# S5 input projection produced channel-major and regrouped through DRAM scratch, with retuned background pacing and GLU PSUM use

A Trainium2 kernel in Tile, reviewed for correctness before it was run.

## The reference

~~~python
import math
import jax, jax.numpy as jnp
from jax import lax
import numpy as np
D_MODEL = 1024
BATCH = 1
SEQ = 1024
DEPTH = 2
N_MIXERS = 2
N_MLA = (DEPTH + 1) // 2
N_SSM = DEPTH // 2
MLA_HEADS = 8
QK_NOPE = 128
QK_ROPE = 64
V_DIM = 128
Q_LORA = 256
KV_LORA = 128
ROPE_THETA = 10000.0
Q_BLOCK = 128
SSM_WIDTH = D_MODEL
GROUP_CH = 16
N_GROUPS = SSM_WIDTH // GROUP_CH
STATE = 64
DT_MIN = 0.001
DT_MAX = 0.1
D_FF = 4 * D_MODEL
ALPHA = (2 * DEPTH) ** 0.25
BETA = (8 * DEPTH) ** -0.25
LN_EPS = 1e-5
RMS_EPS = 1e-6
kernel_name = "hybrid_mla_s5_deepnorm_adaln"
def layer_norm(x, g, b):
    xf = x.astype(jnp.float32)
    mu = jnp.mean(xf, axis=-1, keepdims=True)
    var = jnp.mean(jnp.square(xf - mu), axis=-1, keepdims=True)
    y = (xf - mu) * lax.rsqrt(var + LN_EPS) * g.astype(jnp.float32) + b.astype(jnp.float32)
    return y.astype(x.dtype)
def rms_norm(x, g):
    xf = x.astype(jnp.float32)
    y = xf * lax.rsqrt(jnp.mean(jnp.square(xf), axis=-1, keepdims=True) + RMS_EPS) * g.astype(jnp.float32)
    return y.astype(x.dtype)
def rope_tables(positions):
    inv_freq = ROPE_THETA ** (-jnp.arange(0, QK_ROPE, 2, dtype=jnp.float32) / QK_ROPE)
    ang = positions.astype(jnp.float32)[..., None] * inv_freq
    return jnp.cos(ang), jnp.sin(ang)
def apply_rope(x, cos, sin):
    xf = x.astype(jnp.float32)
    x1, x2 = jnp.split(xf, 2, axis=-1)
    return jnp.concatenate([x1 * cos - x2 * sin, x1 * sin + x2 * cos], axis=-1).astype(x.dtype)
def mla_mixer(h, cos, sin, w_in, q_norm, w_qb, kv_norm, w_kvb, w_o):
    B, L, _ = h.shape
    z = h @ w_in
    cq = rms_norm(z[..., :Q_LORA], q_norm)
    ckv = rms_norm(z[..., Q_LORA:Q_LORA + KV_LORA], kv_norm)
    k_pe = apply_rope(z[..., Q_LORA + KV_LORA:], cos, sin)
    q = (cq @ w_qb).reshape(B, L, MLA_HEADS, QK_NOPE + QK_ROPE)
    q_nope = q[..., :QK_NOPE]
    q_pe = apply_rope(q[..., QK_NOPE:], cos[:, :, None, :], sin[:, :, None, :])
    kv = (ckv @ w_kvb).reshape(B, L, MLA_HEADS, QK_NOPE + V_DIM)
    k_nope = kv[..., :QK_NOPE]
    v = kv[..., QK_NOPE:]
    scale = 1.0 / math.sqrt(QK_NOPE + QK_ROPE)
    nb = L // Q_BLOCK
    qn_b = q_nope.reshape(B, nb, Q_BLOCK, MLA_HEADS, QK_NOPE).transpose(1, 0, 2, 3, 4)
    qp_b = q_pe.reshape(B, nb, Q_BLOCK, MLA_HEADS, QK_ROPE).transpose(1, 0, 2, 3, 4)
    k_idx = jnp.arange(L)
    def attend(args):
        qn, qp, start = args
        s = (jnp.einsum('bqhd,bkhd->bhqk', qn, k_nope)
             + jnp.einsum('bqhr,bkr->bhqk', qp, k_pe)).astype(jnp.float32) * scale
        q_idx = start + jnp.arange(Q_BLOCK)
        causal = k_idx[None, :] <= q_idx[:, None]
        s = jnp.where(causal, s, jnp.float32(-1e30))
        p = jax.nn.softmax(s, axis=-1).astype(v.dtype)
        return jnp.einsum('bhqk,bkhd->bqhd', p, v)
    o = lax.map(attend, (qn_b, qp_b, jnp.arange(nb) * Q_BLOCK))
    o = o.transpose(1, 0, 2, 3, 4).reshape(B, L, MLA_HEADS * V_DIM)
    return o @ w_o
def s5_mixer(h, w_in, log_dt, a_re, a_im, b_re, b_im, c_re, c_im, d_skip, w_glu, b_glu, w_out):
    B, L, _ = h.shape
    u = h @ w_in
    u32 = u.astype(jnp.float32).reshape(B, L, N_GROUPS, GROUP_CH)
    lr = a_re.astype(jnp.float32)
    li = a_im.astype(jnp.float32)
    dt = jnp.exp(log_dt.astype(jnp.float32))[:, None]
    mag = jnp.exp(lr * dt)
    ab_re = mag * jnp.cos(li * dt)
    ab_im = mag * jnp.sin(li * dt)
    den = lr * lr + li * li
    nr = ab_re - 1.0
    coef_re = ((nr * lr + ab_im * li) / den)[..., None]
    coef_im = ((ab_im * lr - nr * li) / den)[..., None]
    br = b_re.astype(jnp.float32)
    bi = b_im.astype(jnp.float32)
    bb_re = coef_re * br - coef_im * bi
    bb_im = coef_re * bi + coef_im * br
    bu_re = jnp.einsum('blgc,gpc->blgp', u32, bb_re)
    bu_im = jnp.einsum('blgc,gpc->blgp', u32, bb_im)
    a_re_t = jnp.broadcast_to(ab_re, (1, L, N_GROUPS, STATE))
    a_im_t = jnp.broadcast_to(ab_im, (1, L, N_GROUPS, STATE))
    def combine(e1, e2):
        a1r, a1i, b1r, b1i = e1
        a2r, a2i, b2r, b2i = e2
        return (a2r * a1r - a2i * a1i,
                a2r * a1i + a2i * a1r,
                a2r * b1r - a2i * b1i + b2r,
                a2r * b1i + a2i * b1r + b2i)
    _, _, xr, xi = lax.associative_scan(combine, (a_re_t, a_im_t, bu_re, bu_im), axis=1)
    y = (jnp.einsum('blgp,gcp->blgc', xr, c_re.astype(jnp.float32))
         - jnp.einsum('blgp,gcp->blgc', xi, c_im.astype(jnp.float32)))
    y = y + d_skip.astype(jnp.float32).reshape(N_GROUPS, GROUP_CH) * u32
    y = y.reshape(B, L, SSM_WIDTH).astype(h.dtype)
    g = jax.nn.gelu(y)
    z = g * jax.nn.sigmoid(g @ w_glu + b_glu)
    return z @ w_out
def sq_relu_mlp(h, w1, b1, w2, b2):
    a = jax.nn.relu(h @ w1 + b1)
    return (a * a) @ w2 + b2
def modulation(cs, w, b):
    m = cs @ w + b
    shift, scale, gate = jnp.split(m, 3, axis=-1)
    return shift[:, None, :], scale[:, None, :], gate[:, None, :]
def setup_inputs(seed: int = 0) -> dict:
    key = jax.random.key(seed)
    ks = iter(jax.random.split(key, 40))
    f32 = jnp.float32
    nrm = lambda shape, s: jax.random.normal(next(ks), shape, f32) * s
    D = D_MODEL
    x = jax.random.normal(next(ks), (BATCH, SEQ, D), f32)
    c = jax.random.normal(next(ks), (BATCH, D), f32)
    offs = jax.random.randint(next(ks), (BATCH, 1), 0, 1024, dtype=jnp.int32)
    positions = offs + jnp.arange(SEQ, dtype=jnp.int32)[None, :]
    mla_w_in = nrm((N_MLA, D, Q_LORA + KV_LORA + QK_ROPE), D ** -0.5)
    mla_q_norm = 1.0 + nrm((N_MLA, Q_LORA), 0.02)
    mla_w_qb = nrm((N_MLA, Q_LORA, MLA_HEADS * (QK_NOPE + QK_ROPE)), Q_LORA ** -0.5)
    mla_kv_norm = 1.0 + nrm((N_MLA, KV_LORA), 0.02)
    mla_w_kvb = nrm((N_MLA, KV_LORA, MLA_HEADS * (QK_NOPE + V_DIM)), KV_LORA ** -0.5)
    mla_w_o = nrm((N_MLA, MLA_HEADS * V_DIM, D), BETA * (MLA_HEADS * V_DIM) ** -0.5)
    ssm_w_in = nrm((N_SSM, D, SSM_WIDTH), D ** -0.5)
    ssm_log_dt = jax.random.uniform(next(ks), (N_SSM, N_GROUPS), f32,
                                    math.log(DT_MIN), math.log(DT_MAX))
    n_idx = jnp.arange(STATE, dtype=f32)
    ssm_a_re = -0.5 + nrm((N_SSM, N_GROUPS, STATE), 0.01)
    ssm_a_im = math.pi * n_idx + nrm((N_SSM, N_GROUPS, STATE), 0.01)
    ssm_b_re = nrm((N_SSM, N_GROUPS, STATE, GROUP_CH), (2 * GROUP_CH) ** -0.5)
    ssm_b_im = nrm((N_SSM, N_GROUPS, STATE, GROUP_CH), (2 * GROUP_CH) ** -0.5)
    ssm_c_re = nrm((N_SSM, N_GROUPS, GROUP_CH, STATE), (2 * STATE) ** -0.5)
    ssm_c_im = nrm((N_SSM, N_GROUPS, GROUP_CH, STATE), (2 * STATE) ** -0.5)
    ssm_d = nrm((N_SSM, SSM_WIDTH), 1.0)
    ssm_w_glu = nrm((N_SSM, SSM_WIDTH, SSM_WIDTH), SSM_WIDTH ** -0.5)
    ssm_b_glu = nrm((N_SSM, SSM_WIDTH), 0.01)
    ssm_w_out = nrm((N_SSM, SSM_WIDTH, D), BETA * SSM_WIDTH ** -0.5)
    mlp_w1 = nrm((DEPTH, D, D_FF), D ** -0.5)
    mlp_b1 = nrm((DEPTH, D_FF), 0.01)
    mlp_w2 = nrm((DEPTH, D_FF, D), BETA * D_FF ** -0.5)
    mlp_b2 = nrm((DEPTH, D), 0.01)
    mod_mix_w = nrm((DEPTH, D, 3 * D), 0.2 * D ** -0.5)
    mod_mix_b = nrm((DEPTH, 3 * D), 0.01)
    mod_ffn_w = nrm((DEPTH, D, 3 * D), 0.2 * D ** -0.5)
    mod_ffn_b = nrm((DEPTH, 3 * D), 0.01)
    ln_mix_g = 1.0 + nrm((DEPTH, D), 0.02)
    ln_mix_b = nrm((DEPTH, D), 0.01)
    ln_ffn_g = 1.0 + nrm((DEPTH, D), 0.02)
    ln_ffn_b = nrm((DEPTH, D), 0.01)
    return {"x": x, "c": c, "positions": positions,
            "mla_w_in": mla_w_in, "mla_q_norm": mla_q_norm, "mla_w_qb": mla_w_qb,
            "mla_kv_norm": mla_kv_norm, "mla_w_kvb": mla_w_kvb, "mla_w_o": mla_w_o,
            "ssm_w_in": ssm_w_in, "ssm_log_dt": ssm_log_dt, "ssm_a_re": ssm_a_re,
            "ssm_a_im": ssm_a_im, "ssm_b_re": ssm_b_re, "ssm_b_im": ssm_b_im,
            "ssm_c_re": ssm_c_re, "ssm_c_im": ssm_c_im, "ssm_d": ssm_d,
            "ssm_w_glu": ssm_w_glu, "ssm_b_glu": ssm_b_glu, "ssm_w_out": ssm_w_out,
            "mlp_w1": mlp_w1, "mlp_b1": mlp_b1, "mlp_w2": mlp_w2, "mlp_b2": mlp_b2,
            "mod_mix_w": mod_mix_w, "mod_mix_b": mod_mix_b,
            "mod_ffn_w": mod_ffn_w, "mod_ffn_b": mod_ffn_b,
            "ln_mix_g": ln_mix_g, "ln_mix_b": ln_mix_b,
            "ln_ffn_g": ln_ffn_g, "ln_ffn_b": ln_ffn_b}
def reference(x, c, positions,
              mla_w_in, mla_q_norm, mla_w_qb, mla_kv_norm, mla_w_kvb, mla_w_o,
              ssm_w_in, ssm_log_dt, ssm_a_re, ssm_a_im, ssm_b_re, ssm_b_im,
              ssm_c_re, ssm_c_im, ssm_d, ssm_w_glu, ssm_b_glu, ssm_w_out,
              mlp_w1, mlp_b1, mlp_w2, mlp_b2,
              mod_mix_w, mod_mix_b, mod_ffn_w, mod_ffn_b,
              ln_mix_g, ln_mix_b, ln_ffn_g, ln_ffn_b):
    cs = jax.nn.silu(c)
    cos, sin = rope_tables(positions)
    for i in range(DEPTH):
        shift, scale, gate = modulation(cs, mod_mix_w[i], mod_mix_b[i])
        h = x * (1.0 + scale) + shift
        j = i // N_MIXERS
        if i % N_MIXERS == 0:
            y = mla_mixer(h, cos, sin, mla_w_in[j], mla_q_norm[j], mla_w_qb[j],
                          mla_kv_norm[j], mla_w_kvb[j], mla_w_o[j])
        else:
            y = s5_mixer(h, ssm_w_in[j], ssm_log_dt[j], ssm_a_re[j], ssm_a_im[j],
                         ssm_b_re[j], ssm_b_im[j], ssm_c_re[j], ssm_c_im[j], ssm_d[j],
                         ssm_w_glu[j], ssm_b_glu[j], ssm_w_out[j])
        x = layer_norm(ALPHA * x + (1.0 + gate) * y, ln_mix_g[i], ln_mix_b[i])
        shift, scale, gate = modulation(cs, mod_ffn_w[i], mod_ffn_b[i])
        h = x * (1.0 + scale) + shift
        y = sq_relu_mlp(h, mlp_w1[i], mlp_b1[i], mlp_w2[i], mlp_b2[i])
        x = layer_norm(ALPHA * x + (1.0 + gate) * y, ln_ffn_g[i], ln_ffn_b[i])
    return x
_drawn_inputs = setup_inputs
def setup_inputs(seed=0):
    import zlib
    import numpy as np
    out = dict(_drawn_inputs(seed))
    spreads = {}
    factors = {'mla_q_norm': 8.0,
     'mla_kv_norm': 8.0,
     'ssm_log_dt': 58.768,
     'ssm_a_re': 64.0,
     'ssm_a_im': 52.32,
     'ssm_b_re': 64.0,
     'ssm_b_im': 64.0,
     'ssm_c_re': 64.0,
     'ssm_c_im': 64.0,
     'ssm_b_glu': 64.0,
     'mlp_b1': 8.0,
     'mlp_b2': 6.098,
     'mod_mix_b': 8.0,
     'mod_ffn_b': 5.077,
     'ln_mix_b': 3.629,
     'ln_ffn_b': 3.715}
    for name, (base, spread) in spreads.items():
        noise = np.random.default_rng([zlib.crc32(name.encode()), seed]).standard_normal(out[name].shape)
        drawn = base * np.exp(spread * noise) if base else spread * noise
        out[name] = __import__('jax').numpy.asarray(drawn.astype(out[name].dtype))
    for name, factor in factors.items():
        out[name] = (out[name] * factor).astype(out[name].dtype)
    return out
~~~

## The kernel before

This version passed the check below.

Parts that the change does not touch are left out, as marked.

~~~python
import math
from contextlib import ExitStack
import concourse.bass as bass
import concourse.tile as tile
from concourse import mybir
from concourse._compat import with_exitstack
from concourse.masks import make_identity
F32 = mybir.dt.float32
F32R = mybir.dt.float32r
I32 = mybir.dt.int32
AF = mybir.ActivationFunctionType
ALU = mybir.AluOpType
AX = mybir.AxisListType
SEQ = 1024
D = 1024
HEADS = 8
NOPE = 128
ROPE = 64
QL = 256
KVL = 128
FF = 4096
NG = 64
GC = 16
NS = 64
T = 8
ALPHA = 4.0 ** 0.25
LN_EPS = 1e-5
RMS_EPS = 1e-6
SM_SCALE = 1.0 / math.sqrt(NOPE + ROPE)
MAGIC = 12582912.0
NEG = -1e30
INV_FREQ = [10000.0 ** (-(2.0 * i) / ROPE) for i in range(ROPE // 2)]
# ... lines 33 to 45 left out
):
    nc = tc.nc
    V, S, P, PE, SY = nc.vector, nc.scalar, nc.gpsimd, nc.tensor, nc.sync
    PSUM = bass.MemoryType.PSUM
    DRAM = bass.MemoryType.DRAM
    def pool(name, bufs=1, side="left", space=None):
        kw = dict(name=name, bufs=bufs, reuse_waits="tile")
        if space is not None:
            kw["space"] = space
        else:
            kw["side"] = side
        return tc.alloc_tile_pool(**kw)
# ... lines 58 to 60 left out
    def f32(ap):
        return ap.bitcast(F32)
    def split(hi, lo, src, eng=None):
        S.activation(hi, src, AF.Copy)
        (eng or V).tensor_tensor(lo, src, f32(hi), ALU.subtract)
    def mm3(ps, lh, ll, rh, rl, start, stop):
        PE.matmul(ps, lh, rh, start=start, stop=False)
        PE.matmul(ps, lh, rl, start=False, stop=False)
        PE.matmul(ps, ll, rh, start=False, stop=stop)
    cst = pool("cst")
    ident = cst.tile([128, 128], F32, name="ident")
    make_identity(nc, ident)
    ones = cst.tile([128, 128], F32, name="ones")
    P.memset(ones, 1.0)
    cmask = cst.tile([128, 128], F32, name="cmask")
# ... lines 76 to 78 left out
    vt1 = cst.tile([128, 128], F32, name="vt1")
    vt2 = cst.tile([128, 128], F32, name="vt2")
    csT = cst.tile([128, 8], F32, name="csT")
    sc1 = cst.tile([128, 2, 8], F32, name="sc1")
    acol = cst.tile([128, 3, 8], F32, name="acol")
    bcol = cst.tile([128, 3, 8], F32, name="bcol")
    ssr = cst.tile([128, 9, NG], F32, name="ssr")
    sgn = cst.tile([128, 1], F32, name="sgn")
    nsgn = cst.tile([128, 1], F32, name="nsgn")
    cst.tile([128, 48], F32, name="pad")
# ... lines 89 to 95 left out
    VC = 96
    VQN = 104
    VKN = 106
    VGLU = 107
# ... lines 100 to 122 left out
    def vexp(wp, dst, src, n, pre):
        xx = wp.tile([128, n], F32, name=pre + "x")
        kk = wp.tile([128, n], F32, name=pre + "k")
        pp = wp.tile([128, n], F32, name=pre + "p")
        ee = wp.tile([128, n], I32, name=pre + "e")
# ... lines 128 to 140 left out
    def sincos(wp, co, si, th, n, pre, pool_eng=False):
        k = wp.tile([128, n], F32, name=pre + "k")
        r = wp.tile([128, n], F32, name=pre + "r")
        z = wp.tile([128, n], F32, name=pre + "z")
        s = wp.tile([128, n], F32, name=pre + "s")
        q = wp.tile([128, n], F32, name=pre + "q")
        m = wp.tile([128, n], F32, name=pre + "m")
        E = P if pool_eng else V
        w = wp.tile([128, n], F32, name=pre + "w") if pool_eng else None
# ... lines 150 to 209 left out
    def tr4():
        return pt_.tile([128, 512], F32, tag="tr", name="tr4")
    v0 = f1.tile([32, 128], F32, name="v0")
# ... lines 213 to 218 left out
    def load_x(t):
        xq.append(xq_p.tile([128, 1024], F32, tag="xq", name="xq"))
        SY.dma_start(xq[t], xrows[t])
    def load_mod(m, half, part):
        if part == 0:
            wm[m, half] = fw.tile([128, 8, 512], F32, tag="wm", name="wm")
# ... lines 225 to 231 left out
    def load_win(k):
        wraw.append(fr.tile([128, 448], F32, tag="wraw", name="wraw"))
# ... lines 234 to 252 left out
    posI = f1.tile([128, 8], I32, name="posI")
# ... lines 254 to 256 left out
    cb = f1.tile([128, 32], F32, name="cb")
    V.tensor_copy(cb, ps[:, 0:32])
    V.tensor_scalar(cb[:, 16:24], ps[:, 16:24], 1.0, None, ALU.add)
    cneg = f1.tile([128, 8], F32, name="cneg")
    ce = f1.tile([128, 8], F32, name="ce")
# ... lines 262 to 266 left out
    pcol = pzB.tile([128, 512], F32, tag="z", name="pcol")
    def xT_of(t):
        hi = hp_.tile([128, 8, 128], F32R, tag="xh", name="xh", bufs=5)
        lo = hp_.tile([128, 8, 128], F32R, tag="xl", name="xl", bufs=5)
# ... lines 271 to 278 left out
    def mod_cols(m, half, cols):
# ... lines 280 to 282 left out
        acc = [f1.tile([128, 512], F32, tag="macc", name="macc", bufs=3)[:, 0:n] for _ in range(nc_)]
# ... lines 284 to 298 left out
    def scaled(k):
        hi, lo = (hp_.tile([128, 448], F32R, tag=g, name=g, bufs=8) for g in ("wh", "wl"))
# ... lines 301 to 311 left out
    def z_mm(t, k):
        if k == 0:
            zt[t] = pzA.tile([128, 512], F32, tag="z", name="zt")
        mm3(zt[t][:, 0:448], xT[t][0][:, k], xT[t][1][:, k], *wk[k], k == 0, k == 7)
    sw = f1.tile([128, 448], F32, name="sw")
    swb = f0.tile([128, 448], F32, name="swb")
# ... lines 318 to 335 left out
    vv = fr.tile([128, 448], F32, tag="wraw", name="vv")
# ... lines 337 to 349 left out
    cosT = f0.tile([128, 8, 32], F32, name="cosT")
    sinT = f0.tile([128, 8, 32], F32, name="sinT")
    pos_f = f1.tile([128, 8], F32, name="pos_f")
    inv = f1.tile([128, 32], F32, name="inv")
    for i in range(32):
        P.memset(inv[:, i:i + 1], INV_FREQ[i])
    ang = f1.tile([128, 8, 32], F32, name="ang")
# ... lines 357 to 360 left out
    rp1 = f0.tile([128, 8, 2, 2, 32], F32, name="rp1")
    rp2 = f0.tile([128, 8, 2, 2, 32], F32, name="rp2")
# ... lines 363 to 366 left out
    def latents(ts):
        n = len(ts)
        t0 = ts[0]
        ss = f0.tile([128, 4, 2], F32, tag="ss", name="ss", bufs=2)
        for i, t in enumerate(ts):
            z = zn[t]
            V.tensor_tensor(z[:, 0:448], z[:, 0:448] if t < 4 else zt[t][:, 0:448], swb, ALU.add)
            junk = f0.tile([128, 256], F32, tag="junk", name="junk")
            S.activation(junk, z[:, 0:256], AF.Square, accum_out=ss[:, i, 0:1])
            junk = f0.tile([128, 256], F32, tag="junk", name="junk")
# ... lines 377 to 379 left out
        ry = f0.tile([128, 4, 2], F32, tag="ry", name="ry", bufs=2)
        rt = f0.tile([128, 8], F32, tag="rt", name="rt", bufs=2)
        ri = f0.tile([128, 8], I32, tag="ri", name="ri", bufs=2)
        rsqrt(ss[:, 0:n].rearrange(fl), ry[:, 0:n].rearrange(fl), rt[:, 0:2 * n], ri[:, 0:2 * n])
        for i, t in enumerate(ts):
# ... lines 385 to 388 left out
            t1 = f0.tile([128, 2, 32], F32, tag="t1", name="t1", bufs=2)
            t2 = f0.tile([128, 2, 32], F32, tag="t2", name="t2", bufs=2)
# ... lines 391 to 396 left out
    for t in range(8):
        zn[t] = f0.tile([128, 512], F32, tag="zn", name="zn", bufs=8)
# ... lines 399 to 414 left out
    cqh = mp.tile([128, 2, 1024], F32R, name="cqh")
    cql = mp.tile([128, 2, 1024], F32R, name="cql")
    ckh = mp.tile([128, 1024], F32R, name="ckh")
    ckl = mp.tile([128, 1024], F32R, name="ckl")
    rC = mp.tile([128, 1024], F32, name="rC")
    rS = mp.tile([128, 1024], F32, name="rS")
    ap1 = pool("ap1")
    mk = pool("mk")
    kE = mk.tile([128, 1024], F32R, name="kE")
    kO = mk.tile([128, 1024], F32R, name="kO")
# ... lines 425 to 447 left out
    z4 = lambda: pzA.tile([128, 512], F32, tag="z", name="z4")
# ... lines 449 to 452 left out
    grow = cst.tile([128, 1024], F32, name="grow0")
    gffn = cst.tile([128, 1024], F32, name="gffn")
# ... lines 455 to 518 left out
    shs = [cst.tile([128, 2, 8], F32, name=f"shs{n}") for n in range(3)]
# ... lines 520 to 535 left out
    pj = lambda: ps_j.tile([128, 512], F32, tag="pj", name="pj")
    hv = Halves([bg_p.tile([128, 1024], F32, name=f"mb{i}") for i in range(2)])
# ... lines 538 to 540 left out
    W = {}
    def load_pair(hp):
        rq = ap1.tile([128, 2, 384], F32, tag="rq", name="rq")
# ... lines 544 to 546 left out
        rk = ap1.tile([128, 512], F32, tag="rk", name="rk")
        SY.dma_start(rk, mla_w_kvb[0][:, hp * 512:(hp + 1) * 512])
        qh = ap1.tile([128, 2, 384], F32R, tag="wqh", name="wqh")
        ql = ap1.tile([128, 2, 384], F32R, tag="wql", name="wql")
        kh = ap1.tile([128, 512], F32R, tag="wkh", name="wkh")
        kl = ap1.tile([128, 512], F32R, tag="wkl", name="wkl")
# ... lines 553 to 555 left out
    Q, K_, ST, VV = {}, {}, {}, {}
    def evac_split(ps, tag, bufs, ap_):
        h = ap_.tile([128, 512], F32R, tag=tag + "h", name=tag + "h", bufs=bufs)
        l = ap_.tile([128, 512], F32R, tag=tag + "l", name=tag + "l", bufs=bufs)
# ... lines 560 to 562 left out
    def qpe(hp, I):
# ... lines 564 to 570 left out
        qr = ap1.tile([128, 512], F32, tag="qr", name="qr", bufs=1)
        qs = ap1.tile([128, 512], F32, tag="qs", name="qs", bufs=1)
# ... lines 573 to 579 left out
        e = ap2.tile([128, 512], F32R, tag="stE", name="stE", bufs=3)
        o = ap2.tile([128, 512], F32R, tag="stO", name="stO", bufs=3)
# ... lines 582 to 616 left out
    PT = {}
    def score(h, i):
        I = i // 4
        w = (i + 1) * 128
        ps = ps_s[i % 2].tile([128, 1024], F32, tag="s", name="s")
# ... lines 622 to 624 left out
        for cc in range((w + 511) // 512):
# ... lines 626 to 632 left out
            ksl = slice(512 * cc, 512 * cc + n)
            PE.matmul(o, st[:, qsl], ks[:, ksl], start=False, stop=False)
            PE.matmul(o, st[:, qsl], kx[:, ksl], start=False, stop=True)
        d = ps[:, i * 128:i * 128 + 128]
        V.tensor_tensor(d, d, cmask, ALU.add)
        mx = ap3.tile([128, 4], F32, tag="mx", name="mx", bufs=4)
        V.reduce_max(mx[:, 0:1], ps[:, 0:w], axis=AX.X)
        V.tensor_scalar(mx[:, 1:2], mx[:, 0:1], -SM_SCALE, None, ALU.mult)
        p = ap3.tile([128, w], F32, tag=f"p{i}", name="p", bufs=1)
# ... lines 642 to 645 left out
        else:
            S.activation(p, p, AF.Copy, scale=mx[:, 3:4])
        PT[h, i] = p
    def pv(h, I):
        hp, hh = divmod(h, 2)
        o = ps_o.tile([128, 512], F32, tag="o", name="o")
        nk = 4 * I + 4
        for kt in range(nk):
            j0 = max(kt - 4 * I, 0)
            tp = tr4()
            for j in range(j0, 4):
                PE.transpose(tp[:, j * 128:j * 128 + 128], PT[h, 4 * I + j][:, kt * 128:kt * 128 + 128], ident)
            ph = ap3.tile([128, 512], F32R, tag="ph", name="ph", bufs=5)
            pl_ = ap3.tile([128, 512], F32R, tag="pl", name="pl", bufs=5)
            c0 = j0 * 128
            S.activation(ph[:, c0:512], tp[:, c0:512], AF.Copy)
            V.tensor_tensor(pl_[:, c0:512], tp[:, c0:512], f32(ph[:, c0:512]), ALU.subtract)
            if j0 == 3:
# ... lines 664 to 666 left out
            vh, vl = VV[hp, kt // 2]
            vsl = slice((kt % 2) * 256 + hh * 128, (kt % 2) * 256 + hh * 128 + 128)
            mm3(o[:, c0:512], vh[:, vsl], vl[:, vsl], ph[:, c0:512], pl_[:, c0:512], kt == 0, kt == nk - 1)
            yield
        S.activation(oT[I][:, h], o, AF.Copy)
    units = [(h, I) for h in range(8) for I in range(2)]
    tiles = [(h, 4 * I + i) for h, I in units for i in range(4)]
# ... lines 674 to 680 left out
    f0.release()
    pa1 = pool("pa1", bufs=2, side="right")
    oT = [pa1.tile([128, 8, 512], F32, tag="pa", name="oT") for _ in range(2)]
    qpe(0, 1)
    step(proj(*units[1]), 100)
    for n, (h, I) in enumerate(units):
# ... lines 687 to 700 left out
        step(pr, 100)
        if n + 3 < len(units) and units[n + 3][0] % 2 == 0:
            qpe(units[n + 3][0] // 2, units[n + 3][1])
        step(bg, 2)
    step(bg, 100)
    for I in range(2):
        tap(f"oT{I}", oT[I])
    for p_ in (*ps_s[::-1], ps_o, ps_j, pt_, bg_p, ap3, ap2, mk, ap1, mp):
        p_.release()
    xp = pool("xp", bufs=8, side="right")
    X = [xp.tile([128, 1024], F32, tag="X", name="X") for t in range(8)]
    pa2 = pool("pa2", bufs=2, side="right")
# ... lines 713 to 715 left out
    def pa_tiles(shape, dt, name):
        return [p_.tile(shape, dt, tag="pa", name=name) for p_ in (pa2, pa2, pa1, pa1)]
    def mm_half():
        return psM.tile([128, 512], F32, tag="mm", name="mm")
    def mm_tile():
        return [mm_half() for _ in range(2)]
    def accumulate(t, ps):
        for h in range(2):
            xh = X[t][:, h * 512:h * 512 + 512]
            V.tensor_tensor(xh, xh, ps[h], ALU.add)
    def tr_tile():
        return psT.tile([128, 512], F32, tag="tr", name="tr")
    def a1_tile():
        return psA.tile([128, 512], F32, tag="a1", name="a1")
    def stats(t, add=None, E=V):
        st = cst.tile([128, 2, 6], F32, tag="bst", name="bst", bufs=2)
        mv = cst.tile([128, 2], F32, tag="bmv", name="bmv", bufs=2)
        y = cst.tile([128, 4], F32, tag="bny", name="bny", bufs=2)
        ti = cst.tile([128, 1], I32, tag="bni", name="bni", bufs=2)
# ... lines 735 to 743 left out
    def norm(t):
        E = P if t < 7 else V
        scaled_rows(t, *stats(t, E=E), E)
    def scaled_rows(t, mu, rs, E=V):
        nm = cst.tile([128, 1], F32, tag="bnm", name="bnm", bufs=2)
        E.tensor_scalar(nm, mu, rs, -1.0, ALU.mult, ALU.mult)
        S.activation(X[t], X[t], AF.Identity, bias=nm, scale=rs)
    def to_hT(ts, n, A, tile=None):
# ... lines 752 to 755 left out
        for k0 in range(0, 8, m):
            ps = (tile or tr_tile)()
            for k in range(m):
                for i, t in enumerate(ts):
                    o = (k * g + i) * 128
                    PE.transpose(ps[:, o:o + 128], X[t][:, (k0 + k) * 128:(k0 + k + 1) * 128], ident)
            for k in range(m):
                q = ps[:, k * g * 128:(k + 1) * g * 128]
                S.activation(q, q, AF.Identity, bias=bcol[:, n, k0 + k:k0 + k + 1], scale=acol[:, n, k0 + k:k0 + k + 1])
            v = ps.rearrange("p (k f) -> p k f", k=m)
            ks, cs_ = slice(k0, k0 + m), slice(c0, c0 + 128 * g)
            S.activation(hi[:, ks, cs_], v, AF.Copy)
            last_ = V.tensor_tensor(lo[:, ks, cs_], v, f32(hi[:, ks, cs_]), ALU.subtract)
        return last_.ins
    def residual(t, ra, rb):
        P.tensor_tensor(X[t], X[t], ra, ALU.mult)
        P.tensor_tensor(X[t], X[t], rb, ALU.add)
    def res_row(wp, v, al=ALPHA, gb2=None, name="rb"):
        r = wp.tile([128, 1024], F32, tag="r4", name=name, bufs=2)
# ... lines 775 to 777 left out
        if gb2 is not None:
            gate, b2 = gb2
            t = wp.tile([128, 1024], F32, tag="wr", name="rt")
# ... lines 781 to 784 left out
    def out_weight(wp, src, gate, k, hi, lo, eng=None):
        r = wp.tile([128, 1024], F32, tag="wr", name="wor")
        d = SY.dma_start(r, src[k * 128:(k + 1) * 128, :])
        (eng or V).tensor_tensor(r, r, gate, ALU.mult)
        split(hi, lo, r)
        return d.ins
    def o_tiles(lhs, w, k_outer=False):
        ps = [mm_tile() if i < 2 else [a1_tile(), a1_tile()] for i in range(len(lhs))]
        one = [(i, hf) for i in range(len(lhs)) for hf in range(2)]
        order = [(i, hf, k) for k in range(8) for i, hf in one] if k_outer else [(i, hf, k) for i, hf in one for k in range(8)]
        for i, hf, k in order:
            sl = slice(hf * 512, hf * 512 + 512)
            mm3(ps[i][hf], *lhs[i](k), w(k)[0][:, sl], w(k)[1][:, sl], k == 0, k == 7)
        return ps
    wp = pool("wp", bufs=2)
    wo_p = [pool(f"wo_p{i}") for i in range(3)]
    wo_k = [wo_p[0 if k < 2 else 1 if k < 7 else 2] for k in range(8)]
    WO = [(wo_k[k].tile([128, 1024], F32R, name=f"woh{k}"), wo_k[k].tile([128, 1024], F32R, name=f"wol{k}"))
          for k in range(8)]
    for k in range(8):
        out_weight(wp, mla_w_o[0], grow, k, *WO[k], eng=P if k in (0, 1, 2, 3) else V)
    rb = res_row(wp, ln_mix_b[0], gb2=(gffn, mlp_b2[0]))
    tok = lambda ap: ap[0].rearrange("(n t) d -> t n d", t=8)
    xr = tok(x)
    def o_stage(t):
        if t % 2 == 0:
            hl = [wp.tile([128, 8, 128], F32R, tag=g, name="oh", bufs=1) for g in ("k4", "a4")]
        elif t in (3, 5):
            hl = [wp.tile([128, 8, 128], F32R, tag="wr", name="oh") for _ in range(2)]
        else:
            hl = [wp.tile([128, 4, 128], F32R, tag="r2", name="oh", bufs=4) for _ in range(4)]
        n = 16 // len(hl)
        parts = [(k0, k0 + n) for k0 in range(0, 8, n)]
        if t < 2:
            parts = [(a, b) for p_ in parts for a, b in ((p_[0], min(p_[1], 7)), (7, p_[1])) if a < b]
        for a, b in parts:
            i = 2 * (a // n)
            for I in range(2):
                sl = slice(64 * I, 64 * I + 64)
                ks = slice(a % n, a % n + b - a)
                split(hl[i][:, ks, sl], hl[i + 1][:, ks, sl],
                      oT[I].rearrange("p h (n s) -> p h n s", s=8)[:, a:b, :, t], P if t > 2 else V)
        return lambda k: (hl[2 * (k // n)][:, k % n], hl[2 * (k // n) + 1][:, k % n])
    hT = [[pa2.tile([128, 8, 512], F32R, tag="pa", name="hT") for _ in range(2)], None]
    def o_end(t, ps):
# ... lines 830 to 832 left out
        norm(t)
        ts = {3: range(4), 6: (4, 5), 7: (6, 7)}.get(t, ())
        if t == 7:
            step(mixer)
        if ts:
            return to_hT(ts, 0, hT, mm_half if t == 7 else None)
    def containers(tiles):
        c = [t_.rearrange("p (u f) -> p u f", u=4) for t_ in tiles]
# ... lines 841 to 846 left out
    NJ = FF // 128
    def mlp(l, hT, bufs_, gate, wp, bg, finish, w1x, rb, pace=0.0):
# ... lines 849 to 851 left out
        def w1_buf(j):
            return w1x if j == 0 else w1b[j % 2]
        def w2_buf(j):
            return w2b[j % 3] if j < last else tuple(q.rearrange("p k f -> p (k f)") for q in w1b[1])
# ... lines 856 to 858 left out
        def load1(j):
            if j >= NJ:
                return
            r = wp.tile([128, 8, 128], F32, tag="wr", name="w1r")
            SY.dma_start(r, w1r[j])
            split(*w1_buf(j), r)
        def load2(j):
            if j >= NJ:
                return
            r = wp.tile([128, 1024], F32, tag="wr", name="w2r")
            d = SY.dma_start(r, mlp_w2[l][j * 128:(j + 1) * 128, :])
            V.tensor_tensor(r, r, gate, ALU.mult)
            split(*w2_buf(j), r)
            return d.ins
        credit = [0.0]
        def tick(w):
            credit[0] += w * pace
            while credit[0] >= 1.0:
                step(bg)
                credit[0] -= 1.0
        def mm1(j, h):
            wh, wl = w1_buf(j)
            hh, hl = hT[h]
            ps = a1_tile()
            for k in range(8):
                mm3(ps, wh[:, k], wl[:, k], hh[:, k], hl[:, k], k == 0, k == 7)
            if l == 0 and j == 5 and h == 0:
                hv.r += Halves([wp.tile([128, 1024], F32, tag="r4", name="mr", bufs=2) for _ in range(2)]).all
            a2 = a2_buf(j, h)
            S.activation(ps, ps, AF.Relu, bias=vt2[:, l * 32 + j:l * 32 + j + 1])
            S.activation(ps, ps, AF.Square)
            S.activation(a2[:, 0], ps, AF.Copy)
            V.tensor_tensor(a2[:, 1], ps, f32(a2[:, 0]), ALU.subtract)
            tick(2.0)
        def mm2(js, h):
            for t in range(4 * h, 4 * h + 4):
                ps = mm_tile()
                sl = slice((t % 4) * 128, (t % 4) * 128 + 128)
                for hf in range(2):
                    cs_ = slice(hf * 512, hf * 512 + 512)
                    for j in js:
                        a2, (wh, wl) = a2_buf(j, h), w2_buf(j)
                        mm3(ps[hf], a2[:, 0, sl], a2[:, 1, sl], wh[:, cs_], wl[:, cs_], j == js[0], j == js[-1])
                if js[-1] == last:
                    finish(t, ps)
# ... lines 904 to 919 left out
        for t in range(8):
            residual(t, ra, rb)
        for g in range(NJ // 2 - 2):
            j = 2 * g + 2
# ... lines 924 to 951 left out
    for t in range(2, 8):
        ps = o_tiles([nxt], WO.__getitem__, t == 7)[0]
        if t < 7:
            nxt = o_stage(t + 1)
            if t == 6:
                hT[1] = [pa1.tile([128, 8, 512], F32R, tag="pa", name="hT") for _ in range(2)]
# ... lines 958 to 961 left out
    cont = containers([pb.tile([128, 4096], F32R, tag="pb", name="pb") for _ in range(4)])
    w1x = tuple(wp.tile([128, 8, 128], F32R, tag=g, name="w1x", bufs=1) for g in ("k4", "a4"))
    prm_d = drm.tile([16, 128, 6, 512], F32, name="prm_d")
    x_d = drm.tile([8, 128, 1024], F32, name="x_d")
    g_d = drm.tile([1, 1024], F32, name="g_d")
    kd = drm.tile([NG, GC, 240], F32, name="kd")
    ABR, C8, ABI, S8, CR, CI, R8, CIS, CRS = range(9)
    def s5_basics(wp):
        class Slices:
            def __init__(self):
                self.t, self.i = wp.tile([128, 1088], F32, tag="r4", name="sl"), 0
# ... lines 973 to 977 left out
        def s64(name):
            return sa.tile([128, NG], F32)
        lr, li, dt, mg, co, si, t1, t2 = [s64(n) for n in ("lr", "li", "dt", "mg", "co", "si", "t1", "t2")]
        for src, dst in ((ssm_a_re, lr), (ssm_a_im, li)):
            raw = wp.tile([128, 128], F32, tag="r2", name="araw", bufs=4)
            for h in range(2):
                SY.dma_start(raw[0:64, h * 64:h * 64 + 64], src[0])
            ps = tr_tile()
            PE.transpose(ps[:, 0:64], raw[0:64], ident[0:64, 0:64])
            V.tensor_copy(dst, ps[:, 0:64])
        SY.dma_start(t1, ssm_log_dt[0].partition_broadcast(128))
# ... lines 989 to 1027 left out
    def s5_params(wp):
        yield from s5_basics(wp)
        rk = wp.tile([128, NG, GC], F32, tag="k4", name="rk5", bufs=1)
        zero = wp.tile([128, 112], F32, tag="r2", name="zero5", bufs=4)
# ... lines 1032 to 1035 left out
        for sb in range(4):
            g0 = 16 * sb
            gs = slice(g0, g0 + 16)
            tA = wp.tile([128, 1088], F32, tag="r4", name="tA")
            tB = wp.tile([128, 1088], F32, tag="r4", name="tB")
            tC = wp.tile([128, 1024], F32, tag="a4", name="tC", bufs=1)
            bb1, bb2, d1, d2 = [tA[:, i * 256:i * 256 + 256].rearrange("p (g c) -> p g c", g=16) for i in range(4)]
            R = tB[:, 0:1024].rearrange("p (i g t) -> p i g t", i=2, g=32)
            H = tC[:, 0:256].rearrange("p (i g t) -> p i g t", i=2, g=16)
# ... lines 1045 to 1069 left out
            for i in range(2):
                for h in range(2):
                    r = slice(64 * h, 64 * h + 64)
                    S.activation(xy[r, i], H[r, i ^ h], AF.Copy, scale=-1.0 if (i, h) == (1, 0) else 1.0)
            yield
            p1 = wp.tile([128, 16, 16], F32, tag="r2", name="p1", bufs=4)
            p2 = wp.tile([128, 16, 16], F32, tag="r2", name="p2", bufs=4)
# ... lines 1077 to 1081 left out
            tq = wp.tile([128, 16, 16], F32, tag="r2", name="tq", bufs=4)
# ... lines 1083 to 1089 left out
            cn = wp.tile([128, 2, 2, 2, 64], F32, tag="r2", name="cn", bufs=4)
            for blk in range(2):
                rows = slice((2 * sb + blk) * 128, (2 * sb + blk + 1) * 128)
                for v, pair in enumerate(((ssm_c_re, ssm_c_im), (ssm_c_im, ssm_c_re))):
                    for h in range(2):
                        SY.dma_start(cn[:, v, blk, h], pair[h][0].rearrange("g c p -> (g c) p")[rows])
            ps = tr_tile()
            for i in range(4):
                PE.transpose(ps[:, i * 128:i * 128 + 128], cn[:, i // 2, i % 2].rearrange("p h f -> p (h f)"), ident)
            V.tensor_scalar(tA[:, 512:768], ps[:, 0:256], nsgn, None, ALU.mult)
            V.tensor_scalar(tA[:, 768:1024], ps[:, 256:512], -1.0, None, ALU.mult)
            yield
            for bb in range(4):
# ... lines 1103 to 1105 left out
                def comb(x1, y1, x2, y2, op):
                    t1 = wp.tile([128, 512], F32, tag="r2", name="cb1", bufs=4)
                    t2 = wp.tile([128, 512], F32, tag="r2", name="cb2", bufs=4)
# ... lines 1109 to 1115 left out
                a_ = comb(pw(0, 0), lo_(bb1), pw(1, 0), lo_(bb2), ALU.subtract)
                ps = tr_tile()
                for g in range(4):
                    PE.transpose(ps[:, g * 128:g * 128 + 128], a_[:, g * 128:g * 128 + 128], ident)
                ev = wp.tile([128, 512], F32, tag="r2", name="ev", bufs=4)
                S.activation(ev, ps, AF.Copy)
                SY.dma_start(prm_d[b, :, 0], ev)
                ev = wp.tile([128, 512], F32, tag="r2", name="ev", bufs=4)
                ev4, ps4 = [q.rearrange("p (g i f) -> p g i f", g=4, i=2) for q in (ev, ps)]
                S.activation(ev4[:, :, 0], ps4[:, :, 1], AF.Copy)
                S.activation(ev4[:, :, 1], ps4[:, :, 0], AF.Copy, scale=-1.0)
                SY.dma_start(prm_d[b, :, 1], ev)
                ps = tr_tile()
                for g in range(4):
                    PE.matmul(ps[:, g * 16:g * 16 + 16], a_[:, g * 128:g * 128 + 128], d1[:, 4 * bb + g],
                              start=True, stop=True)
                V.tensor_copy(rk[:, g0 + 4 * bb:g0 + 4 * bb + 4].rearrange("p g c -> p (g c)"), ps[:, 0:64])
                yield
                w_ = comb(pw(0, 1), lo_(d1), pw(1, 1), lo_(d2), ALU.add)
                SY.dma_start(prm_d[b, :, 2], w_)
                nw = wp.tile([128, 512], F32, tag="r2", name="nw", bufs=4)
                S.activation(nw[0:64], w_[0:64], AF.Copy, scale=-1.0)
                SY.dma_start(prm_d[b, 0:64, 3], w_[64:128])
                SY.dma_start(prm_d[b, 64:128, 3], nw[0:64])
                yield
                f1_ = lambda a: a[:, ls].unsqueeze(3).to_broadcast(sh)
                f2_ = lambda i: R[:, i, 16 + 4 * bb:20 + 4 * bb].unsqueeze(2).to_broadcast(sh)
                w_ = comb(f1_(xy[:, 0]), f2_(0), f1_(xy[:, 1]), f2_(1), ALU.add)
                for h in range(4):
                    SY.dma_start(prm_d[b, 64 * (h % 2):64 * (h % 2) + 64, 4 + h // 2], w_[64 * (h // 2):64 * (h // 2) + 64])
                yield
        dd = wp.tile([128, 1088], F32, tag="r4", name="dd")[0:16, 0:1024]
        SY.dma_start(dd, ssm_d[0].partition_broadcast(16))
        dd = dd.rearrange("p (g c) -> p g c", c=16)
        V.tensor_tensor(dd, dd, ident[0:16, 0:16].unsqueeze(1).to_broadcast([16, NG, 16]), ALU.mult)
        V.tensor_tensor(rk[0:16], rk[0:16], dd, ALU.add)
        for s in range(8):
            SY.dma_start(kd[:, :, 112 + 16 * s:128 + 16 * s].rearrange("g a c -> a g c"), rk[16 * s:16 * s + 16])
        yield
    def tr512():
        return tr_tile()
    hv = Halves([wp.tile([128, 512], F32, tag="r2", name="mb", bufs=4) for _ in range(4)])
    bg = chain(mod_all(1, mod_mix_w[1], mod_mix_b[1], 24, 0, 1, grow, tr512, hv),
               mod_all(2, mod_ffn_w[1], mod_ffn_b[1], 72, 1, 0, None, tr512, hv, g_d), mod_flush(hv), s5_params(wp))
    T5 = {}
    gTf = []
    kdr = kd.rearrange("g a f -> a g f")
    wir = ssm_w_in[0].rearrange("(k p) f -> p k f", p=128)
    WI = {}
    def u_load(qr):
        WI[qr] = [xp.tile([128, 2, 2, 256], F32R, tag="X", name="wi") for _ in range(4)]
        for i in range(4):
            if i % 2 == 0:
                r2 = wp.tile([128, 2, 2, 256], F32, name="wir", **(dict(tag="a4", bufs=1) if qr else dict(tag="wr")))
            r = r2[:, i % 2]
            SY.dma_start(r, wir[:, 2 * i:2 * i + 2, qr * 256:qr * 256 + 256])
            split(WI[qr][i][:, :, 0], WI[qr][i][:, :, 1], r, V if qr else P)
    def u_strip(qr, s):
        ps = a1_tile()[:, 0:256]
        for k in range(8):
            hh, hl = [q[:, k, (s % 4) * 128:(s % 4) * 128 + 128] for q in T5["h"][s // 4]]
            w_ = WI[qr][k // 2]
            mm3(ps, hh, hl, w_[:, k % 2, 0], w_[:, k % 2, 1], k == 0, k == 7)
        S.activation(U[:, qr % 2, :, 7 - s], ps.rearrange("p (g c) -> p g c", g=16), AF.Copy)
    def finish0(t, ps):
        accumulate(t, ps)
        if t == 0:
            step(bg, 1000)
            q = [p_.tile([128, 8, 512], F32R, tag=g, name="h5") for p_, g in ((pa2, "pa"), (pa2, "pa"), (pa1, "pa"), (pb, "pb"))]
            T5["h"] = [q[0:2], q[2:4]]
        norm(t)
        SY.dma_start(x_d[t], X[t])
        if t % 2:
            to_hT((t - 1, t), 1, T5["h"], mm_half if t == 7 else None)
        if t == 5:
            u_load(0)
    mixer = mlp(0, hT, cont, gffn, wp, bg, finish0, w1x, rb, pace=0.6)
    next(mixer)
    mixer.send(o_end(7, ps))
    step(mixer, 100)
    U = pa1.tile([128, 2, 16, 8, GC], F32, tag="pa", name="U")
    tzG = {}
    BK = {}
    def front(b):
        pt = pb.tile([128, 8, 4, 128], F32, tag="pb", name="pt")
        SY.dma_start(pt[:, 0:6].rearrange("p a b c -> p a (b c)"), prm_d[b])
        if b % 2 == 0:
            tz = wp.tile([128, 8, 128], F32, tag="r4", name="tz")
            for s in range(8):
                SY.dma_start(tz[16 * s:16 * s + 16], kdr[:, 4 * b:4 * b + 8, 16 * s:16 * s + 128])
            tzG[0] = tz
            tzG[1] = {}
        ps = tr_tile()
        for g in range(4):
            gl = (4 * b + g) % 16
            PE.transpose(ps[:, g * 128:g * 128 + 128],
                         U[:, (b // 4) % 2, gl].rearrange("p s c -> p (s c)"), ident)
        ug, w = pt[:, 6], pt[:, 7]
        S.activation(ug.rearrange("p g n -> p (g n)"), ps, AF.Copy)
        pvv = mm_tile()
        for i in range(2):
            for g in range(4):
                PE.matmul(pvv[i][:, g * 128:g * 128 + 128], pt[:, i, g], ug[:, g],
                          start=True, stop=True)
        if b % 2 == 0:
            zz = wp.tile([128, 2, 4, 128], F32, tag="wr", name="zz")
            zc, zs = zz[:, 0], zz[:, 1]
        else:
            zc, zs = [wp.tile([128, 4, 128], F32, tag="r2", name="zz", bufs=4) for _ in range(2)]
# ... lines 1225 to 1232 left out
        for z_, eng, i in ((zc, P, 4), (zs, V, 5)):
            eng.memset(z_[:, :, 0:1], 0.0)
            eng.tensor_tensor(z_[:, :, 1:128], w[:, :, 0:127], pt[:, i, :, 0:127], ALU.mult)
        BK[b] = (pt, ug, zs, zc, tzG[0], tzG[1])
    def back(b):
        pt, ug, zs, zc, tz, G = BK.pop(b)
        py = a1_tile()
        for g in range(4):
            o = py[:, g * 128:g * 128 + 128]
            PE.matmul(o, ug[:, g], tz[:, (4 * b + g) % 8], start=True, stop=False)
            PE.matmul(o, zs[:, g], pt[:, 3, g], start=False, stop=False)
            PE.matmul(o, zc[:, g], pt[:, 2, g], start=False, stop=True)
        if b % 2 == 0:
            G[0] = wp.tile([128, 8, 128], F32, tag="k4", name="G", bufs=1)
        G = G[0]
# ... lines 1248 to 1250 left out
        if b % 2:
            k = b // 2
            gTf.append(xp.tile([128, 1024], F32, tag="X", name="gTf"))
            for h in range(2):
                ps = tr_tile()
                for i in range(4):
                    PE.transpose(ps[:, i * 128:i * 128 + 128], G[:, 4 * h + i], ident)
                S.activation(gTf[k][:, h * 512:h * 512 + 512], ps, AF.Copy)
    for s in range(8):
        u_strip(0, s)
    strips = {0: (1, 0, 2), 1: (1, 2, 4), 2: (1, 4, 6), 3: (1, 6, 8), 5: (2, 0, 2), 6: (2, 2, 5), 7: (2, 5, 8),
              9: (3, 0, 2), 10: (3, 2, 5), 11: (3, 5, 8)}
    for b in range(16):
        if b in (0, 3, 7):
            u_load((0, 3, 7).index(b) + 1)
        qr, s0, s1 = strips.get(b, (0, 0, 0))
        for s in range(s0, s1):
            u_strip(qr, s)
        front(b)
        while len(BK) > 2:
            back(min(BK))
# ... lines 1272 to 1276 left out
    for k in range(8):
        split(gTh[k], gTl[k], gTf[k])
    zT = [[pb.tile([128, 8, 512], F32R, tag="pb", name="zT") for _ in range(2)] for _ in range(2)]
    r5 = [[wp.tile([128, 512], F32, tag="r2", name="r5", bufs=4) for _ in range(2)] for _ in range(2)]
# ... lines 1281 to 1285 left out
    for m in range(8):
        r = wp.tile([128, 8, 128], F32, tag="wr", name="wgr")
        SY.dma_start(r, wgr[m])
        gh, gl = [wp.tile([128, 8, 128], F32R, tag=g, name="wg", bufs=n)
                  for g, n in ((("r4", 2), ("r4", 2)) if m % 2 == 0 else (("k4", 1), ("a4", 1)))]
        split(gh, gl, r)
        for hf in range(2):
            sl = slice(hf * 512, hf * 512 + 512)
            ps = a1_tile()
            for k in range(8):
                mm3(ps, gh[:, k], gl[:, k], gTh[k][:, sl], gTl[k][:, sl], k == 0, k == 7)
            S.activation(ps, ps, AF.Sigmoid, bias=vt1[:, VGLU + m:VGLU + m + 1])
            V.tensor_tensor(ps, gTf[m][:, sl], ps, ALU.mult)
            split(zT[hf][0][:, m], zT[hf][1][:, m], ps)
    q = pa_tiles([128, 4, 1024], F32R, "wo")
    WO = [(q[k // 4][:, k % 4], q[2 + k // 4][:, k % 4]) for k in range(8)]
    SY.dma_start(gffn, g_d[0].partition_broadcast(128))
    for k in range(8):
        d = out_weight(wp, ssm_w_out[0], grow, k, *WO[k])
    X = [xp.tile([128, 1024], F32, tag="X", name="X") for t in range(8)]
# ... lines 1306 to 1313 left out
    with tc.issue_after(d):
        reload(7)
    rb = res_row(wp, ln_mix_b[1], gb2=(gffn, mlp_b2[1]))
    hT = [None, None]
    def z_of(t):
        sl = slice((t % 4) * 128, (t % 4) * 128 + 128)
        return lambda k: (zT[t // 4][0][:, k, sl], zT[t // 4][1][:, k, sl])
    outr = tok(out)
    def finish1(t, ps):
        if t == 0:
            T5["rows"] = [res_row(wp, v, al=1.0) for v in (ln_ffn_g[1], ln_ffn_b[1])]
        g, b = T5["rows"]
        if t < 6:
            scaled_rows(t, *stats(t, ps))
# ... lines 1328 to 1331 left out
        for h in range(2):
# ... lines 1333 to 1335 left out
            SY.dma_start(outr[t][:, sl], X[t][:, sl])
    mixer = None
    for t0, n in ((0, 3), (3, 1), (4, 1), (5, 1), (6, 1), (7, 1)):
        for t, ps in zip(range(t0, t0 + n), o_tiles([z_of(t) for t in range(t0, t0 + n)], WO.__getitem__, n > 1)):
            accumulate(t, ps)
            norm(t)
            if t % 4 == 3:
                hT[t // 4] = [pb.tile([128, 8, 512], F32R, tag="pb", name="hT") for _ in range(2)]
                if t == 7:
                    cont = containers(pa_tiles([128, 4096], F32R, "ct"))
                    w1x = tuple(wp.tile([128, 8, 128], F32R, tag=g, name="w1x", bufs=1) for g in ("k4", "a4"))
                    mixer = mlp(1, hT, cont, gffn, wp, iter(()), finish1, w1x, rb)
                    next(mixer)
                    step(mixer)
                for ts in ((4, 5), (6, 7)) if t == 7 else (range(4),):
                    split_ = to_hT(ts, 2, hT, mm_half if t == 7 else None)
    mixer.send(split_)
    step(mixer, 100)
    for p_ in (pb, wp, psM, psA, psT, pa2, xp, pa1, drm, cst):
        p_.release()
_INS = ['x', 'c', 'positions', 'mla_w_in', 'mla_q_norm', 'mla_w_qb', 'mla_kv_norm', 'mla_w_kvb', 'mla_w_o',
        'ssm_w_in', 'ssm_log_dt', 'ssm_a_re', 'ssm_a_im', 'ssm_b_re', 'ssm_b_im', 'ssm_c_re', 'ssm_c_im',
        'ssm_d', 'ssm_w_glu', 'ssm_b_glu', 'ssm_w_out', 'mlp_w1', 'mlp_b1', 'mlp_w2', 'mlp_b2',
        'mod_mix_w', 'mod_mix_b', 'mod_ffn_w', 'mod_ffn_b', 'ln_mix_g', 'ln_mix_b', 'ln_ffn_g', 'ln_ffn_b']
_OUTS = [((1, 1024, 1024), 'float32')]
def kernel(**inputs):
# ... lines 1362 to 1368 left out
    for name in _INS:
        a = _np.ascontiguousarray(inputs[name])
        arrays[f"in_{name}_dram"] = a
        args.append(nc.dram_tensor(f"in_{name}_dram", a.shape, _mybir.dt.from_np(a.dtype), kind="ExternalInput").ap())
    for i, (shape, dtype) in enumerate(_OUTS):
        dt = _mybir.dt.from_np(_np.dtype(dtype))
        args.append(nc.dram_tensor(f"out_{i}_dram", shape, dt, kind="ExternalOutput").ap())
# ... lines 1376 to 1381 left out
~~~

## The change

The S5 input projection now keeps the weights stationary and streams 512 token columns, so each matmul fills a whole PSUM bank and u comes out with channels on partitions. Each 128-channel block is stored in a DRAM scratch tile, and `front` reads it back with eight DMAs in the (step, channel) partition order the Toeplitz matmuls need, which removes the PE transposes. The weights are loaded in eight 128-channel blocks, two of them early. The background generator starts later at a slightly higher pace, and the GLU and projection outputs use two PSUM pools, the GLU outputs alternating between them.

~~~diff
--- before.py
+++ after.py
@@ -869,9 +869,9 @@
             d = SY.dma_start(r, mlp_w2[l][j * 128:(j + 1) * 128, :])
             V.tensor_tensor(r, r, gate, ALU.mult)
             split(*w2_buf(j), r)
             return d.ins
-        credit = [0.0]
+        credit = [-14.0]
         def tick(w):
             credit[0] += w * pace
             while credit[0] >= 1.0:
                 step(bg)
@@ -1159,25 +1159,25 @@
                mod_all(2, mod_ffn_w[1], mod_ffn_b[1], 72, 1, 0, None, tr512, hv, g_d), mod_flush(hv), s5_params(wp))
     T5 = {}
     gTf = []
     kdr = kd.rearrange("g a f -> a g f")
-    wir = ssm_w_in[0].rearrange("(k p) f -> p k f", p=128)
+    wir = ssm_w_in[0].rearrange("(k p) (m f) -> m p k f", p=128, f=128)
+    ud = [drm.tile([128, 1024], F32, name=f"ud{m}") for m in range(8)]
     WI = {}
-    def u_load(qr):
-        WI[qr] = [xp.tile([128, 2, 2, 256], F32R, tag="X", name="wi") for _ in range(4)]
-        for i in range(4):
-            if i % 2 == 0:
-                r2 = wp.tile([128, 2, 2, 256], F32, name="wir", **(dict(tag="a4", bufs=1) if qr else dict(tag="wr")))
-            r = r2[:, i % 2]
-            SY.dma_start(r, wir[:, 2 * i:2 * i + 2, qr * 256:qr * 256 + 256])
-            split(WI[qr][i][:, :, 0], WI[qr][i][:, :, 1], r, V if qr else P)
-    def u_strip(qr, s):
-        ps = a1_tile()[:, 0:256]
+    def u_load(m):
+        r = wp.tile([128, 8, 128], F32, name="wir", **(dict(tag="wr") if m < 2 else dict(tag="a4", bufs=1)))
+        SY.dma_start(r, wir[m])
+        WI[m] = [xp.tile([128, 8, 128], F32R, tag="X", name="wi") for _ in range(2)]
+        split(*WI[m], r, P if m < 2 else V)
+    def u_half(m, hf):
+        ps = a1_tile() if hf == 0 and m < 3 else mm_half()
+        wh, wl = WI[m]
+        hh, hl = T5["h"][hf]
         for k in range(8):
-            hh, hl = [q[:, k, (s % 4) * 128:(s % 4) * 128 + 128] for q in T5["h"][s // 4]]
-            w_ = WI[qr][k // 2]
-            mm3(ps, hh, hl, w_[:, k % 2, 0], w_[:, k % 2, 1], k == 0, k == 7)
-        S.activation(U[:, qr % 2, :, 7 - s], ps.rearrange("p (g c) -> p g c", g=16), AF.Copy)
+            mm3(ps, wh[:, k], wl[:, k], hh[:, k], hl[:, k], k == 0, k == 7)
+        S.activation(U[:, m % 4, hf * 512:hf * 512 + 512], ps, AF.Copy)
+        if hf:
+            SY.dma_start(ud[m], U[:, m % 4])
     def finish0(t, ps):
         accumulate(t, ps)
         if t == 0:
             step(bg, 1000)
@@ -1188,13 +1188,14 @@
         if t % 2:
             to_hT((t - 1, t), 1, T5["h"], mm_half if t == 7 else None)
         if t == 5:
             u_load(0)
-    mixer = mlp(0, hT, cont, gffn, wp, bg, finish0, w1x, rb, pace=0.6)
+            u_load(1)
+    mixer = mlp(0, hT, cont, gffn, wp, bg, finish0, w1x, rb, pace=0.66)
     next(mixer)
     mixer.send(o_end(7, ps))
     step(mixer, 100)
-    U = pa1.tile([128, 2, 16, 8, GC], F32, tag="pa", name="U")
+    U = pa1.tile([128, 4, 1024], F32, tag="pa", name="U")
     tzG = {}
     BK = {}
     def front(b):
         pt = pb.tile([128, 8, 4, 128], F32, tag="pb", name="pt")
@@ -1204,15 +1205,12 @@
             for s in range(8):
                 SY.dma_start(tz[16 * s:16 * s + 16], kdr[:, 4 * b:4 * b + 8, 16 * s:16 * s + 128])
             tzG[0] = tz
             tzG[1] = {}
-        ps = tr_tile()
-        for g in range(4):
-            gl = (4 * b + g) % 16
-            PE.transpose(ps[:, g * 128:g * 128 + 128],
-                         U[:, (b // 4) % 2, gl].rearrange("p s c -> p (s c)"), ident)
         ug, w = pt[:, 6], pt[:, 7]
-        S.activation(ug.rearrange("p g n -> p (g n)"), ps, AF.Copy)
+        us = ud[b // 2].rearrange("(g c) (s n) -> s c g n", c=16, s=8)
+        for s in range(8):
+            SY.dma_start(ug[(7 - s) * 16:(8 - s) * 16], us[s][:, (4 * b) % 8:(4 * b) % 8 + 4])
         pvv = mm_tile()
         for i in range(2):
             for g in range(4):
                 PE.matmul(pvv[i][:, g * 128:g * 128 + 128], pt[:, i, g], ug[:, g],
@@ -1255,18 +1253,18 @@
                 ps = tr_tile()
                 for i in range(4):
                     PE.transpose(ps[:, i * 128:i * 128 + 128], G[:, 4 * h + i], ident)
                 S.activation(gTf[k][:, h * 512:h * 512 + 512], ps, AF.Copy)
-    for s in range(8):
-        u_strip(0, s)
-    strips = {0: (1, 0, 2), 1: (1, 2, 4), 2: (1, 4, 6), 3: (1, 6, 8), 5: (2, 0, 2), 6: (2, 2, 5), 7: (2, 5, 8),
-              9: (3, 0, 2), 10: (3, 2, 5), 11: (3, 5, 8)}
+    u_load(2)
+    for hf in range(2):
+        for m in range(2):
+            u_half(m, hf)
     for b in range(16):
-        if b in (0, 3, 7):
-            u_load((0, 3, 7).index(b) + 1)
-        qr, s0, s1 = strips.get(b, (0, 0, 0))
-        for s in range(s0, s1):
-            u_strip(qr, s)
+        m = b // 2 + 2
+        if m < 8:
+            if b % 2 == 0 and m > 2:
+                u_load(m)
+            u_half(m, b % 2)
         front(b)
         while len(BK) > 2:
             back(min(BK))
     while BK:
@@ -1290,9 +1288,9 @@
                   for g, n in ((("r4", 2), ("r4", 2)) if m % 2 == 0 else (("k4", 1), ("a4", 1)))]
         split(gh, gl, r)
         for hf in range(2):
             sl = slice(hf * 512, hf * 512 + 512)
-            ps = a1_tile()
+            ps = a1_tile() if hf == 0 else mm_half()
             for k in range(8):
                 mm3(ps, gh[:, k], gl[:, k], gTh[k][:, sl], gTl[k][:, sl], k == 0, k == 7)
             S.activation(ps, ps, AF.Sigmoid, bias=vt1[:, VGLU + m:VGLU + m + 1])
             V.tensor_tensor(ps, gTf[m][:, sl], ps, ALU.mult)
~~~

## The check

The check is the build for the chip, then a run in the instruction-level simulator with its race detector on. The run must end, and the outputs must be finite and agree with the reference within bounds. The ways it can end:

A. it passes
B. a data race: two accesses to the same memory (SBUF, PSUM or DRAM) that nothing orders, a PSUM bank conflict among them
C. a semaphore race: a wait that different increments can meet, or an increment or clear that is not ordered with a wait and can change what the wait sees
D. deadlock or hang: instructions wait on each other for ever, whether the build finds the cycle, the simulator stops, or the run times out
E. NaN or inf turns up in an output or on the way
F. wrong values: finite, but they differ from the reference by more than the check allows
G. a read of memory that was never written or still holds another tile's data, or an access out of bounds
H. the build refuses the kernel: no space, an operand or instruction that the hardware rules do not allow, or a check of the builder such as low-precision accumulation
I. the chip stops the program with an error

## The review, before the run

**Layout of u (highest risk).** `tok` puts token 8n+t in tile t. The old strip code shows step s at columns `(s % 4) * 128` of `T5["h"][s // 4]`. `u_half` writes `U[:, m % 4, hf * 512:hf * 512 + 512]`, so a U column is s·128+n, which matches the "(s n)" split of `ud`.
- Rows are "(g c)" with c=16. Batch b reads block b//2, groups (4b)%8 to +3. The global group is 8(b//2)+(4b)%8+g = 4b+g, as before.
- The old code stored strip s at index `7 - s` and transposed it to partitions (7−s)·16+c. The new destination `ug[(7 - s) * 16:(8 - s) * 16]` is the same.
- Both DMA sides are [16, 4, 128] with 512-byte runs. The eight DMAs cover all 128 partitions of `pt[:, 6]`, so nothing stays unwritten.

**Matmul operands.** `wh[:, k]` is [128 p, 128 f] and `hh[:, k]` is [128 p, 512], so the output is [128, 512] fp32, exactly one bank. `mm3` keeps all three split products, and one start/stop chain covers 24 matmuls. Precision is unchanged.

**DRAM bounce.** `SY.dma_start(ud[m], U[:, m % 4])` is issued only under `if hf`, after both halves in program order. The reader needs m=b//2.
- Blocks 0 and 1 are stored before the loop. Block m≥2 is stored at b=2(m−2)+1 and first read at b=2m.
- `ud` are Tile DRAM tiles with distinct names, tracked like `prm_d` and `kd`, which already make a write-then-read trip on the same queue.
- Block m+4 overwrites U slot m%4. That write-after-read on the store is tracked too.

**Slots of tag X (8).** At t==5 four weight tiles are taken. X[0..5] have had their last use by then, and X[6], X[7] are live, so 6 are in use.
- `u_load(2)` makes 4+2=6, with every X dead.
- From b=2 each `u_load(m)` comes after the last use of WI[m−1]. Before `u_load(7)` at b=10, gTf[0..3] are live, so the count is 6.
- The final eight gTf tiles find every weight dead. First-write order follows code order, so no slot cycle appears.

**Other SBUF tags.** `wr` takes two staging tiles at t==5, as before, then two live `zz` tiles. `a4` holds one staging tile at a time; `tC` is finished because `step(bg, 1000)` runs at t==0. `pb` holds three `pt` plus one hT part, unchanged. U is still 4096 fp32 per partition in `pa1`.

**PSUM.** `o_tiles` with three rows already needs four `mm` and two `a1` tiles. `u_half` and the GLU drain each tile with no other held. `front` takes two `mm` tiles and `back` one `a1`. Reuse follows tracked reads, and groups in flight lie in separate banks. Dropping `tr_tile` from `front` only reduces pressure.

**Pacing.** `credit = [-14.0]` delays steps without reordering the generator. The `mm1` ticks alone give 64·2·0.66−14 ≈ 70 against 77 before; any `mm2` ticks would narrow that gap. Whatever remains is drained in `finish0` at t==0, before `to_hT(..., 1, ...)` needs the columns. The extra r4 buffers at j==5 may now join `hv.r` nearer the first background step. Adding free buffers early should be harmless, but `Halves` is not shown. For l=1 the pace is 0 and the generator is empty.

**Names.** `m` and `hf` are outer variables. Both already were in the GLU loops, and the helpers shown take both as arguments or bind them locally. The hidden lines of `front` presumably do not use the removed `ps`.

**Least trusted place:** the `ud` round trip, where a strided DRAM read must wait for a full store issued on the same queue. The Trainium skill page "DMA: Bandwidth & Descriptors" says sharing a queue does not order dependent DMAs, so the completion wait is essential. Tile emits it here as for `prm_d`.

Chances: A 88%, B 2%, C 1%, D 3%, E 0.5%, F 2%, G 1.5%, H 1.5%, I 0.5%.

Forecast: A

## The result

The version passed the check. It also gave the right result on a Trainium2 chip.

## Which parts matter

Each of these was run through the same check:

- the change without its part at lines 873 to 873 (from `credit = [0.0]`) of the kernel before: passed the check
- the change without its part at lines 1208 to 1214 (from `ps = tr_tile()`) of the kernel before: was refused by the build ("ValueError: Input dims and shape must have the same length. input_dims = [["p"], ["s"], ["c"]], input_shape = [128] /   line 1378, in kernel: kernel_body(tc, *args) /   line 1270, in kernel_body: front(b)")

## Why

**The regrouping of u.** The old path transposed strips to place step s, channel c at partition (7−s)·16+c. The new path must produce the same layout without a transpose.
- `U[:, m % 4, hf * 512:hf * 512 + 512]` puts step s, index n at column s·128+n of each row of `ud[m]`. The view `"(g c) (s n) -> s c g n"` with `c=16, s=8` reads exactly that.
- The target `ug[(7 - s) * 16:(8 - s) * 16]` restores the reversed step order, and `(4 * b) % 8` picks the four groups of block b//2 that are global groups 4b to 4b+3.
- Both sides are [16, 4, 128], and the eight DMAs cover all 128 partitions.
- Writing s in place of 7−s would reverse the steps and give finite wrong values (not run).

**The DRAM round trip.** The store stands under `if hf:`, after both halves of the block. Blocks 0 and 1 are stored before the loop. Block m≥2 is stored at trip 2m−3, and `front(2m)` reads it first. All of these are on `SY`, but sharing a queue does not order them. What orders them is that `ud` and `U` are tracked tiles, so the load waits for the store to complete. The same tracking holds block m+4 back from `U` slot m%4 until block m's store has read it. Storing after the first half would have sent half a block that was never written, or an older block (not run).

**SBUF slots.** Tag `X` has eight slots.
- At t==5 the two early loads take four while X[6] and X[7] are still needed, which makes six.
- `u_load(2)` adds two after layer 0 has ended, which again makes six.
- At b=10, `back(7)` has run, so four `gTf` tiles are live. `u_load(7)` adds two, since block 6 was last used at b=9.

The last four `gTf` tiles are first written from `back(9)` on, after block 7's last use at b=11. No first write therefore waits on a tile that is used later. `U` keeps 4096 fp32 per partition, as before.

**PSUM.** A [128, 512] fp32 result is one bank, and each group is one chain of 24 matmuls under `mm3`. The three-row `o_tiles` call already holds four `mm` and two `a1` tiles at once. `u_half` and the GLU each drain a tile by tracked instructions before it is written again.

**Pacing.** The generator's order is fixed; the offset and pace change when each step runs. Whatever is left is drained by `step(bg, 1000)` at t==0, before `to_hT((t - 1, t), 1, ...)` in `finish0` needs its columns.

**What the runs decide.** With `credit = [0.0]` restored and the rest kept, the version still passed, so correctness does not hang on the delay. With the old transpose part restored in `front`, the build refused it: `U[:, (b // 4) % 2, gl]` on the new [128, 4, 1024] `U` leaves one dimension, and the three-name pattern cannot apply. That run shows only that the two edits belong together. It says nothing about the order of store and load, since it never reached the simulator.

**Not settled.** The 0.66 pace, the early second load and the choice of PSUM pool were not run apart. No run removes an ordering edge, and no run shows a gain in speed.

## On a chip

This version also gave the right result on a Trainium2 chip, so here the simulator pass carried over. The place to look for a dependence on chip timing is the `ud` round trip: by the skill page "DMA: Bandwidth & Descriptors" a dependent load must wait on the store's completion semaphore. The race detector, which covers DRAM, reported no unordered access, and the one chip run is one sample of the timing. Nothing shown compares the time on the chip before and after.

## The review in hindsight

The forecast was right. Two steps decided it. The first followed one element of u from token tile to `U` column to `ud` row to `ug` partition, and matched it with the old transposed position (7−s)·16+c. The second counted tag `X` with real numbers at t==5, at `u_load(2)` and at b=10, and found six of eight each time.

The review also put its least trust in the `ud` round trip and named the completion wait as what makes it sound, rather than the shared queue. The pass with the race detector on agrees with that. Its judgement that the −14 offset only delays steps agrees with the run without that part, which also passed.

Two points were left as presumptions on lines that are not printed: that the rest of `front` does not use the removed `ps`, and that adding the `hv.r` buffers near the first background step does no harm. The pass is consistent with both. The runs show no flaw in the review's argument.

## What to carry to other kernels

When a transpose is replaced by a bounce through DRAM, follow one element through every index map on both paths, reversed orders included, and check that the reads fill every partition the next instruction uses. Then check that the load waits for the store's completion, since the same DMA queue does not order them. When an offset or pace only shifts when a fixed sequence runs, look for the point that drains the rest before its results are needed. Where a layout and its reader change together, leaving one part out may fail on shape alone and prove nothing about ordering.
